# A change to a kernel

A Trainium2 kernel in raw Bass. Each change is traced through the code before it is run; then its result is given, and at the end why.

## The inputs

From the reference program:

~~~python
D_MODEL = 1024
BATCH = 1
SEQ = 1024
DEPTH = 1
D_MIX = D_MODEL
HEAD_DIM = 64
D_HYENA = D_MIX // 2
D_FOURIER = D_MIX - D_HYENA
N_HYENA_HEADS = D_HYENA // HEAD_DIM
N_FOURIER_GROUPS = D_FOURIER // HEAD_DIM
N_MIX_HEADS = N_HYENA_HEADS + N_FOURIER_GROUPS
D_IN_PROJ = 3 * D_HYENA + D_FOURIER
SHORT_CONV = 3
FILTER_EMB = 33
FILTER_BANDS = (FILTER_EMB - 1) // 2
FILTER_ORDER = 64
N_INNER_MLPS = 2
DECAY_FAST_PCT = 0.3
DECAY_SLOW_PCT = 1.5
DECAY_TARGET = 1e-2
N_GROUPS = 4
EXPERTS_PER_GROUP = 8
N_EXPERTS = N_GROUPS * EXPERTS_PER_GROUP
TOP_K = 2
D_EXPERT = D_MODEL // 2
MOE_BLOCK = 128
EPS = 1e-6
CHUNK = 64
BAND_CHUNKS = 9
ATTN_HEADS = 8
ATTN_WIDTH = ATTN_HEADS * HEAD_DIM
POOL_WINDOWS = (2, 4, 8, 16)
POOL_GROUPS = len(POOL_WINDOWS)
POOL_WIDTH = D_MODEL // 2
POOL_GROUP_DIM = POOL_WIDTH // POOL_GROUPS
MAX_REL_DIST = 256
N_REL = 2 * MAX_REL_DIST + 1
D_FF = 2816
CONV_WIDTH = 3
N_BRANCH = 2
_drawn_inputs = setup_inputs
def setup_inputs(seed=0):
    out = dict(first_inputs(seed))
    for name, value in second_inputs(seed + 1).items():
        if name != "x":
            out[name + "_2"] = value
    return out
def setup_inputs(seed=0):
    import zlib
    import numpy as np
    out = dict(_drawn_inputs(seed))
    spreads = {}
    factors = {'f_b_in': 3.695,
     'f_freq': 3.945,
     'b_group': 5.377,
     'b_router': 4.203,
     'b_gate_2': 8.0,
     'rel_bias_2': 6.346,
     'conv_b_2': 6.838}
    for name, (base, spread) in spreads.items():
        noise = np.random.default_rng([zlib.crc32(name.encode()), seed]).standard_normal(out[name].shape)
        drawn = base * np.exp(spread * noise) if base else spread * noise
        out[name] = jnp.asarray(drawn.astype(out[name].dtype))
    for name, factor in factors.items():
        out[name] = (out[name] * factor).astype(out[name].dtype)
    return out
~~~

## The kernel

This version passes the check below. Parts that the changes do not touch are left out, as marked.

~~~python
from contextlib import ExitStack, contextmanager
import numpy as np
import concourse.bass as bass
from concourse import mybir
ALU = mybir.AluOpType
ACT = mybir.ActivationFunctionType
AX_X = mybir.AxisListType.X
F32 = mybir.dt.float32
I32 = mybir.dt.int32
F32R = mybir.dt.float32r
P = 128
SEQ = 1024
D = 1024
TT = SEQ // P
KT = D // P
BANK = 512
# ... lines 17 to 25 left out
JT = HALF // P
# ... lines 27 to 38 left out
UNIT = 2 * D
OWN_SLOTS = 9
RAW_SLOTS = OWN_SLOTS + TT * D // UNIT
SPLIT_SLOTS = 4
# ... lines 43 to 65 left out
WINDOWS = (2, 4, 8, 16)
# ... lines 67 to 88 left out
        self.sem = sem
# ... lines 90 to 103 left out
class SplitRing:
    def __init__(self, nc, m, mem, name, slots, shape, raw, raw_in=None, first_raw=None, parts=None):
        self.nc = nc
        self.raw = raw
        self.first_raw = first_raw or raw
        self.high_part, self.rest_part = parts or [mem.enter_context(nc.sbuf_tensor(f"{name}_{part}", [P, slots] + shape, F32R))
                                                   for part in ("high", "rest")]
        self.raw_in = raw_in or [m.sem(f"{name}_raw_in{s}") for s in range(slots)]
        self.high_done = [m.sem(f"{name}_high_done{s}") for s in range(slots)]
        self.rest_done = [m.sem(f"{name}_rest_done{s}") for s in range(slots)]
# ... lines 114 to 116 left out
    def load(self, engine, s, use, source, first=False):
# ... lines 118 to 120 left out
    def high(self, act, s, use, first=False):
        act.wait_ge(self.raw_in[s], (use + 1) * 16)
        if not first:
            act.wait_ge(self.used[s], use)
        self.nc.scalar.activation(self.high_part[:, s], self.place(s, use), ACT.Copy).then_inc(self.high_done[s], 1)
    def rest(self, dve, s, use):
        dve.wait_ge(self.high_done[s], use + 1)
        self.nc.vector.tensor_tensor(self.rest_part[:, s], self.place(s, use), self.high_part[:, s].bitcast(F32), ALU.subtract) \
            .then_inc(self.rest_done[s], 1)
# ... lines 130 to 133 left out
class WideProduct:
# ... lines 135 to 137 left out
        self.nc, self.xT, self.weight, self.raw, self.ps = nc, xT, weight, raw, ps
# ... lines 139 to 156 left out
        self.nc.scalar.activation(self.x[0][:, t % 2, :, :], self.xT[:, :, t * P:(t + 1) * P], ACT.Copy) \
            .then_inc(self.x_high, 1)
    def tile_rest(self, dve, t):
        dve.wait_ge(self.x_high, t + 1)
        self.nc.vector.tensor_tensor(self.x[1][:, t % 2, :, :], self.xT[:, :, t * P:(t + 1) * P],
                                     self.x[0][:, t % 2, :, :].bitcast(F32), ALU.subtract).then_inc(self.x_rest, 1)
    def tile_product(self, pe, t, free, count, between=None):
        pe.wait_ge(self.x_rest, t + 1)
        if t >= 2:
            pe.wait_ge(free, count)
        for k in range(KT):
            if t == 0:
                pe.wait_ge(self.w_rest, k + 1)
            if k == KT - 2 and between is not None:
                between()
            for half in range(2):
                cols = slice(half * BANK, (half + 1) * BANK)
                last = product(self.nc, self.ps[:, t % 2, half, :], (self.x[0][:, t % 2, k, :], self.x[1][:, t % 2, k, :]),
                               (self.w[0][:, k, cols], self.w[1][:, k, cols]), start=(k == 0), stop=(k == KT - 1))
        last.then_inc(self.done, 1)
def residue(n):
    return n // JT + 2 * (n // 2 % 2)
def quarter_rows(A, n, a):
    rows = A["half_tables"][n, a * 2 * P:(a + 1) * 2 * P, 0:QUART]
    return rows.rearrange("(p s) f -> p s f", s=2)
class Filter:
    def __init__(self, nc, m, mem):
        assert 2 * F_ORDER == P
        self.size = mem.enter_context(nc.sbuf_tensor("filter_size", [P, D_HYENA], F32))
        self.w_out = mem.enter_context(nc.sbuf_tensor("f_w_out", [P, 2 * D_HYENA], F32))
# ... lines 187 to 209 left out
def project_first(nc, m, A, hT, filt):
    with ExitStack() as mem:
        sem = m.sem
        S = 2
        PAIRS = 3
# ... lines 215 to 219 left out
        ps = mem.enter_context(nc.psum_tensor("proj_ps", [P, PAIRS, 2, BANK], F32))
# ... lines 221 to 239 left out
        high_done = sem("norm1_high_done")
        out_done = sem("norm1_out_done")
# ... lines 242 to 280 left out
        def _(pe):
            def product_part(c, half, ks):
                cols = slice(half * BANK, (half + 1) * BANK)
# ... lines 284 to 496 left out
def transform_mixes(nc, m, A, filt):
    with ExitStack() as mem:
        def sb(name, shape, dt=F32):
            return mem.enter_context(nc.sbuf_tensor(name, shape, dt))
        sem = m.sem
        SLOTS = 4
# ... lines 503 to 511 left out
        ps = mem.enter_context(nc.psum_tensor("mix_ps", [P, 8, BANK], F32))
# ... lines 513 to 551 left out
        mixed = sem("mix_mixed")
# ... lines 553 to 559 left out
        normed = sem("head_normed0")
# ... lines 561 to 905 left out
        sem = m.sem
# ... lines 907 to 917 left out
        raw = m.K[:].rearrange("p a b f c -> p (a b f c)").rearrange("p (n c) -> p n c", c=SEQ)
# ... lines 919 to 936 left out
        normed = sem("head_normed")
# ... lines 938 to 948 left out
        hT_done = sem("norm2_hT_done")
# ... lines 950 to 1022 left out
            def turn(t):
                pe.wait_ge(added, t + 1)
                if t:
                    pe.wait_ge(hT_done, t)
                else:
                    pe.wait_ge(normed, 2 * KT)
                for k in range(KT):
                    last = nc.tensor.transpose(ps_t[:, k // 4, k % 4 * P:(k % 4 + 1) * P], m.res[:, t, k:D:KT], m.ident[:])
                last.then_inc(turned, 1)
# ... lines 1032 to 1212 left out
        self.before = sb("before", [P, P])
# ... lines 1214 to 1217 left out
        self.count = sb("count_row", [P, CAP])
# ... lines 1219 to 1221 left out
        self.loaded = m.sem("router_in")
# ... lines 1223 to 1236 left out
        self.up = A["w_up"][0].rearrange("e (p k) n -> e p (k n)", p=P)
# ... lines 1238 to 1251 left out
        self.raw = [m.early_raw[:, s, :] for s in range(len(self.FIRST))] + [own[:, s, :] for s in order] + [lent[:, s, :] for s in range(RAW_SLOTS - OWN_SLOTS)]
        self.raw_in = m.expert_raw_in
        self.high_done = m.sem("expert_high_done")
        self.rest_done = m.sem("expert_rest_done")
        self.used = m.sem("expert_unit_used")
    def add_parts(self, nc, mem):
        self.high_part = mem.enter_context(nc.sbuf_tensor("expert_high", [P, SPLIT_SLOTS, UNIT], F32R))
        self.rest_part = mem.enter_context(nc.sbuf_tensor("expert_rest", [P, SPLIT_SLOTS, UNIT], F32R))
# ... lines 1260 to 1267 left out
    def high(self, act, n):
        act.wait_ge(self.raw_in[n % RAW_SLOTS], 16 * (n // RAW_SLOTS + 1))
        if n >= SPLIT_SLOTS:
            act.wait_ge(self.used, n - SPLIT_SLOTS + 1)
        self.nc.scalar.activation(self.high_part[:, n % SPLIT_SLOTS, :], self.raw[n % RAW_SLOTS], ACT.Copy) \
            .then_inc(self.high_done, 1)
    def rest(self, dve, n):
        dve.wait_ge(self.high_done, n + 1)
        s = n % SPLIT_SLOTS
        self.nc.vector.tensor_tensor(self.rest_part[:, s, :], self.raw[n % RAW_SLOTS],
                                     self.high_part[:, s, :].bitcast(F32), ALU.subtract).then_inc(self.rest_done, 1)
# ... lines 1279 to 1286 left out
class Rows:
    SLOTS = 3
# ... lines 1289 to 1300 left out
        sem = m.sem
        before, idx, limits, ps = router.before, router.idx, router.limits, router.ps
# ... lines 1303 to 1514 left out
def experts(nc, m, A, weights, taken):
    with ExitStack() as mem:
        def sb(name, shape, dt=F32):
            return mem.enter_context(nc.sbuf_tensor(name, shape, dt))
        sem = m.sem
        S = 2
# ... lines 1521 to 1589 left out
        def left(act, s, w):
            nc.scalar.activation(y[:, s, 0:BANK], ps_y[0:CAP, 0, :], ACT.Copy, scale=w).then_inc(y_left, 1)
# ... lines 1592 to 1668 left out
            def turn(b):
                pe.wait_ge(rows_in[b % R], 16 * (b // R + 1))
                if b:
                    pe.wait_ge(x_rest_done, b)
                turn_rows(pe, b % R)
# ... lines 1674 to 1731 left out
        def _(act):
# ... lines 1733 to 1753 left out
            count = over_count(act)
# ... lines 1755 to 1795 left out
        def _(dve):
# ... lines 1797 to 1816 left out
            count = over_count(dve)
# ... lines 1818 to 1872 left out
class SecondBlocks:
    H = KT // 2
    def __init__(self, nc, m):
        self.high_part, self.rest_part = (at_row(nc, m, f"hT3_{part}", row, [P, KT, SEQ], F32R)
                                          for part, row in (("high", 20), ("rest", 28)))
# ... lines 1878 to 1884 left out
    def place(self, given, plain, mixed):
        B = TokenBlocks
        if given in (B.T1, B.T2, B.T3):
# ... lines 1888 to 1890 left out
    def raw(self, given):
        return self.fourth_raw[:] if given == TokenBlocks.T4 else self.place(given, None, self.mixed_raw)
    def high(self, given):
        return self.place(given, self.high_part, self.mixed_high)
    def rest(self, given):
        return self.place(given, self.rest_part, self.mixed_rest)
    def parts(self, given, k):
        return self.high(given)[:, k, :], self.rest(given)[:, k, :]
class SecondPairs:
    PAIRS = [("u", 0), ("u", 2)] + [("g", d) for d in range(KT)] + [("k", c) for c in range(HT)]
    N = len(PAIRS)
    FIRST_GATE, LAST_GATE = PAIRS.index(("g", 0)), PAIRS.index(("g", KT - 1))
    FIRST_KEY = PAIRS.index(("k", 0))
    PLAN = [job for f in range(N) for job in
            [(f, "P1"), (f, "P2")] + ([(f - 1, "P4"), (f - 1, "P3")] if f else []) + [(f, "P6"), (f, "P5"), (f, "P7")]] \
        + [(N - 1, "P4"), (N - 1, "P3")]
    AT = {job: n for n, job in enumerate(PLAN)}
    SUM_OF = {"P5": 0, "P6": 1, "P7": 2, "P3": 3}
    def __init__(self):
        B = TokenBlocks
# ... lines 1911 to 1928 left out
def project_second(nc, m, A, blocks):
    with ExitStack() as mem:
        sem = m.sem
        H = KT // 2
        B = TokenBlocks
        pairs = SecondPairs()
        PAIRS, PLAN, AT, N, SUM_OF = pairs.PAIRS, pairs.PLAN, pairs.AT, pairs.N, pairs.SUM_OF
        JOIN = pairs.joins()
        SLOTS, AHEAD = 5, 4
        ring = m.value_ring
        tile_in = m.combined_rows.tile_in
        PAD = max(WINDOWS)
# ... lines 1941 to 1946 left out
        op_high = at_row(nc, m, "second_op_high", 36, [P, SLOTS, H, P], F32R)
# ... lines 1948 to 1957 left out
        raw = flat[:, 0:4 * D].rearrange("p (u s h k c) -> p u s h k c", u=2, s=2, h=2, k=H)
# ... lines 1959 to 1963 left out
        ps = mem.enter_context(nc.psum_tensor("second_ps", [P, 8, BANK], F32))
# ... lines 1965 to 1967 left out
        normed = sem("final_normed")
# ... lines 1969 to 1971 left out
        out_done = sem("norm3_out_done")
# ... lines 1973 to 1975 left out
        mixed = sem("norm3_mixed")
# ... lines 1977 to 1979 left out
        high_done, rest_done = sem("pair_high_done"), sem("pair_rest_done")
# ... lines 1981 to 1994 left out
        w2 = A["w_in_2"][0].rearrange("(h k p) n -> p h k n", p=P, k=H)
        SUM_ORDER = {"P5": 1, "P6": 2, "P7": 3, "P3": 4}
        MIXED_OF = {B.T1: 3, B.T3: 5, B.T2: 6, B.T4: 8}
        KEPT_OF = [t // 2 if t < 4 else 2 for t in range(TT)]
        POOLED_AT = {AT[1, "P7"]: 0, AT[1, "P3"]: 1, AT[3, "P2"]: 2, AT[3, "P7"]: 3}
# ... lines 2000 to 2006 stand in the diff
        def halves(row):
            return row.rearrange("p (h c) -> p h c", h=2)
        def entry(f, s):
            return 2 * (f - pairs.FIRST_GATE) + s
        def into(f, s, half):
            kind, c = PAIRS[f]
            cols = slice(half * BANK, (half + 1) * BANK)
# ... lines 2014 to 2024 left out
        def _(sp):
# ... lines 2026 to 2088 left out
            sp.wait_ge(joined, JOIN[N - 1, "C11"])
# ... lines 2090 to 2094 left out
            for i in range(3):
                sp.wait_ge(gate_stored[i], 16 * len(range(i, 2 * KT, 3)))
        @block.tensor
# ... lines 2098 to 2114 stand in the diff
                                   ring.parts(k // 2, k % 2), start=(k == 0), stop=(k == KT - 1))
                last.then_inc(v_mm, 1)
            def pool_product(g):
# ... lines 2118 to 2121 left out
                else:
                    pe.wait_ge(pool_scaled, g)
                for half in range(2):
# ... lines 2125 to 2136 stand in the diff
                if f == 0 and name in ("P6", "P5", "P7", "P4"):
                    pe.wait_ge(block_rest, ("P6", "P5", "P7", "P4").index(name) + 1)
                if name == "P1" and f >= 2:
                    pe.wait_ge(corner_out, f - 1)
                if name == "P2" and f >= 2:
# ... lines 2142 to 2156 left out
        def _(act):
# ... lines 2158 to 2166 left out
            def value_leaves(t):
                act.wait_ge(v_mm, t + 1)
                if t >= 4:
                    act.wait_ge(v_stored[t % 4], 16)
                nc.scalar.activation(v_rows[:, t % 4, :], ps[:, 6 + t % 2, :], ACT.Copy).then_inc(v_out, 1)
            def high(n):
                if n >= len(PLAN):
                    return
                f, name = PLAN[n]
                if name in SUM_OF:
                    act.wait_ge(sums_done, 4 * f + SUM_ORDER[name])
                else:
                    act.wait_ge(w_in[f % 2], 64 * (f // 2 + 1))
                if n >= SLOTS:
                    act.wait_ge(used, n - SLOTS + 1)
                nc.scalar.activation(op_high[:, n % SLOTS], operand(f, name), ACT.Copy).then_inc(high_done, 1)
# ... lines 2183 to 2213 left out
            for t in range(TT + 2):
# ... lines 2215 to 2218 left out
                if 1 <= t <= TT:
                    act.wait_ge(squared[0], min(t + 1, TT))
                    square(1, t - 1)
# ... lines 2222 to 2229 stand in the diff
                value_leaves(t)
            block_split(0, B.T2)
            block_split(1, B.T1)
            for n, (f, name) in enumerate(PLAN):
                high(n + AHEAD)
# ... lines 2235 to 2265 left out
        def _(dve):
# ... lines 2267 to 2286 left out
            def whole(place, k, tokens):
                rows, cols = slice(k, k + H), slice(tokens, tokens + BANK)
# ... lines 2289 to 2318 left out
            def rest(n):
                if n >= len(PLAN):
                    return
                f, name = PLAN[n]
                dve.wait_ge(high_done, n + 1)
                nc.vector.tensor_tensor(op_rest[:, n % SLOTS], operand(f, name), op_high[:, n % SLOTS].bitcast(F32), ALU.subtract) \
                    .then_inc(rest_done, 1)
# ... lines 2326 to 2328 left out
            def free(f, s):
# ... lines 2330 to 2338 left out
            def join(f, name):
                s, half, part, product_name, count = {"C11": (0, 0, part1, "P2", 1), "C12": (0, 1, part2, "P3", 2),
# ... lines 2341 to 2409 left out
def band_attention(nc, m, A):
    with ExitStack() as mem:
        def sb(name, shape, dt=F32):
            return mem.enter_context(nc.sbuf_tensor(name, shape, dt))
        sem = m.sem
        R = 3
        ITEMS = [(i, c) for i in reversed(range(TT)) for c in range(HT)]
        N = len(ITEMS)
# ... lines 2418 to 2455 left out
        PER_BANK = BANK // P
# ... lines 2457 to 2476 left out
            def turn(n):
                nk = key_tiles(ITEMS[n][0])
                for at in range(2 * nk):
                    h, j = at // nk, at % nk
                    if j == 0:
                        pe.wait_ge(exp_done, 2 * n + h + 1)
                    if at % PER_BANK == 0 and n:
                        pe.wait_ge(probT_done, copies_before(n - 1) + min(at // PER_BANK + 1, copies(n - 1)))
                    last = nc.tensor.transpose(ps_p[:, at * P:(at + 1) * P], score[:, n % R, h, j * P:(j + 1) * P], m.ident[:])
                    if at % PER_BANK == PER_BANK - 1 or at == 2 * nk - 1:
                        last.then_inc(turned, 1)
# ... lines 2488 to 2513 left out
        def _(act):
# ... lines 2515 to 2519 left out
            def leave(n, b):
                tiles = slice(b * PER_BANK, min((b + 1) * PER_BANK, 2 * key_tiles(ITEMS[n][0])))
# ... lines 2522 to 2592 left out
class Branches:
    S = 2
# ... lines 2595 to 2611 left out
def gated_mix(nc, m, A):
    with ExitStack() as mem:
        sem = m.sem
        own = m.branches
        S, G = own.S, own.GATE_SLOTS
        w_high = at_row(nc, m, "branch_w_high", 41, [P, 2, S, HT, P], F32R)
        data_high, data_rest = (m.att_high, m.pool_high), (m.att_rest, m.pool_rest)
        ps = mem.enter_context(nc.psum_tensor("branches_ps", [P, 2, S, 2, BANK], F32))
# ... lines 2620 to 2623 left out
        mixed = sem("branches_mixed")
# ... lines 2625 to 2639 left out
        def _(pe):
            for d in range(KT):
                for n, s in enumerate(BRANCHES):
# ... lines 2643 to 2647 left out
                    for half in reversed(range(2)):
                        cols = slice(half * BANK, (half + 1) * BANK)
# ... lines 2650 to 2667 left out
        def _(dve):
# ... lines 2669 to 2673 left out
            def mix(d):
                def halves(data):
                    return data.rearrange("p (h c) -> p h c", h=2)
                gate, row = own.gate[:, d % G], halves(m.mixT[:, d, :])
                dve.wait_ge(own.gate_in[d % G], 16 * (d // G + 1))
                dve.wait_ge(branch_mm, S * d + 1)
                nc.vector.tensor_tensor(halves(gate[:, 1, :]), halves(gate[:, 1, :]), ps[:, d % 2, 1], ALU.mult) \
                    .then_inc(pool_gated, 1)
                dve.wait_ge(branch_mm, S * d + 2)
                nc.vector.tensor_tensor(row, halves(gate[:, 0, :]), ps[:, d % 2, 0], ALU.mult).then_inc(att_gated, 1)
                dve.wait_ge(pool_gated, d + 1)
                dve.wait_ge(att_gated, d + 1)
                nc.vector.tensor_tensor(row, row, halves(gate[:, 1, :]), ALU.add).then_inc(mixed, 1)
# ... lines 2687 to 2695 left out
class PostNorm:
# ... lines 2697 to 2699 left out
        self.res = res
# ... lines 2701 to 2710 left out
        self.left_psum = m.sem(f"{name}_left_psum")
# ... lines 2712 to 2720 left out
    def vector_part(self, nc, dve, m, t, ps, res_in, res=None):
        res = self.res[:, t, :] if res is None else res
        if t == 0:
            dve.wait_ge(self.gamma_in, 16)
        dve.wait_ge(res_in, 16)
        dve.wait_ge(self.rms_done, t + 1)
        nc.vector.reciprocal(self.rstd[:, t:t + 1], self.rms[:, t:t + 1]).then_inc(self.rstd_done, 1)
        dve.wait_ge(self.rstd_done, t + 1)
        nc.vector.scalar_tensor_tensor(out=self.scaled[:, t % 2, :].rearrange("p (h c) -> p h c", h=2), in0=ps,
                                       scalar=self.rstd[:, t:t + 1],
                                       in1=self.gamma[:].rearrange("p (h c) -> p h c", h=2),
                                       op0=ALU.mult, op1=ALU.mult).then_inc(self.left_psum, 1)
        dve.wait_ge(self.left_psum, t + 1)
        nc.vector.tensor_tensor(res, res, self.scaled[:, t % 2, :], ALU.add) \
            .then_inc(self.added, 1)
def mix_output(nc, m, A, raw, blocks, up):
    with ExitStack() as mem:
        sem = m.sem
        norm = PostNorm(nc, m, mem, "mix_post", m.res)
        ps = mem.enter_context(nc.psum_tensor("w_o_ps", [P, 2, 2, BANK], F32))
        ps_t = mem.enter_context(nc.psum_tensor("norm4_ps", [P, 2, KT, P], F32))
        wide = WideProduct(nc, m, mem, "w_o", m.mixT, A["w_o_2"][0], raw, m.w_o_in, ps)
        sums, rms, rstd = (mem.enter_context(nc.sbuf_tensor(f"norm4_{part}", [P, TT], F32)) for part in ("sums", "rms", "rstd"))
        scaled = mem.enter_context(nc.sbuf_tensor("norm4_scaled", [P, 2, D], F32))
# ... lines 2745 to 2748 left out
        turned = sem("norm4_turned")
        hT_done = sem("norm4_hT_done")
        kept = [sem(f"res_kept{i}") for i in range(3)]
        KEPT_OF = [0] * 4 + [1] * 2 + [2] * 2
        res_tile_in = [sem(f"mix_res_in{t}") for t in range(TT)]
        block = mem.enter_context(nc.Block())
        @block.sync
        def _(sp):
            sp.dma_start(norm.gamma[:], A["norm_mix_post_2"].to_broadcast([P, D])).then_inc(norm.gamma_in, 16)
            for t in range(TT):
                sp.wait_ge(wide.w_rest, t + 1)
                sp.dma_start(m.res[:, t, :], m.res_dram[t * P:(t + 1) * P, :]).then_inc(res_tile_in[t], 16)
            for t in range(TT):
                sp.wait_ge(norm.added, t + 1)
# ... lines 2763 to 2770 left out
        def _(pool):
            (a11, a12), (a21, a22) = [[up.raw[:, 0, s, h] for h in range(2)] for s in range(2)]
            pool.wait_ge(up.loaded[0], 64)
            pool.wait_ge(kept[1], 32)
            pool.wait_ge(scaled_done, 6)
            nc.gpsimd.tensor_tensor(up.sums[:, 0], a21, a22, ALU.add).then_inc(blocks.sums_done, 1)
            pool.wait_ge(blocks.sums_done, 1)
            nc.gpsimd.tensor_tensor(up.sums[:, 1], up.sums[:, 0], a11, ALU.subtract).then_inc(blocks.sums_done, 1)
            nc.gpsimd.tensor_tensor(up.sums[:, 2], a11, a21, ALU.subtract).then_inc(blocks.sums_done, 1)
            pool.wait_ge(blocks.sums_done, 2)
            nc.gpsimd.tensor_tensor(up.sums[:, 3], a12, up.sums[:, 1], ALU.subtract).then_inc(blocks.sums_done, 1)
        @block.tensor
        def _(pe):
            def turn(t):
                pe.wait_ge(scaled_done, t + 1)
                if t >= 2:
                    pe.wait_ge(hT_done, t - 1)
                for k in range(KT):
                    last = nc.tensor.transpose(ps_t[:, t % 2, k, :], scaled[:, t % 2, k * P:(k + 1) * P], m.ident[:])
                last.then_inc(turned, 1)
            for t in range(TT):
                wide.tile_product(pe, t, norm.left_psum, t - 1, between=None if t == 0 else lambda: turn(t - 1))
            turn(TT - 1)
        @block.scalar
        def _(act):
            def second_norm(t):
                act.wait_ge(norm.added, t + 1)
                act.wait_ge(norm.squared, t + 1)
                nc.scalar.activation(norm.squares[:], m.res[:, t, :], ACT.Square, accum_out=sums[:, t:t + 1]) \
                    .then_inc(squared, 1)
                act.wait_ge(squared, t + 1)
                nc.scalar.activation(rms[:, t:t + 1], sums[:, t:t + 1], ACT.Sqrt, bias=m.eps[:], scale=1.0 / D) \
                    .then_inc(rms_done, 1)
            wide.tile_high(act, 0)
            for k in range(KT):
                wide.weight_high(act, k)
            wide.tile_high(act, 1)
            for t in range(TT):
                act.wait_ge(wide.done, t + 1)
                if t + 2 < TT:
                    wide.tile_high(act, t + 2)
# ... lines 2812 to 2825 stand in the diff
            gamma = m.params[:, at:at + KT].unsqueeze(2).to_broadcast([P, KT, P])
            def normed(t):
                dve.wait_ge(rms_done, t + 1)
                nc.vector.reciprocal(rstd[:, t:t + 1], rms[:, t:t + 1]).then_inc(rstd_done, 1)
                dve.wait_ge(rstd_done, t + 1)
                if t >= 2:
                    dve.wait_ge(turned, t - 1)
                nc.vector.tensor_scalar(scaled[:, t % 2, :], m.res[:, t, :], rstd[:, t:t + 1], None, ALU.mult) \
                    .then_inc(scaled_done, 1)
            def turn_out(t):
                dve.wait_ge(turned, t + 1)
                dve.wait_ge(wide.x_rest, t + 1)
                nc.vector.tensor_tensor(m.mixT[:, :, t * P:(t + 1) * P], ps_t[:, t % 2, :, :], gamma, ALU.mult) \
                    .then_inc(hT_done, 1)
            def operand_rest(n):
                dve.wait_ge(blocks.op_high_done, n + 1)
                nc.vector.tensor_tensor(blocks.op_rest[:, n], up.raw[:, 0, 0, n], blocks.op_high[:, n].bitcast(F32),
                                        ALU.subtract).then_inc(blocks.op_rest_done, 1)
            def mix(i, steps):
                dve.wait_ge(hT_done, TT // 2 + i + 1)
                blocks.mix(dve, i, steps)
            B = TokenBlocks
            wide.tile_rest(dve, 0)
            for k in range(KT):
                wide.weight_rest(dve, k)
            wide.tile_rest(dve, 1)
# ... lines 2852 to 2875 stand in the diff
        H = KT // 2
        self.mixed_at = nc.sbuf_base + -nc.sbuf_base % 32
        self.mixed_raw = mem.enter_context(nc.sbuf_tensor("mixed_blocks", [P, 3, H, BANK], F32))
        self.high_done = m.sem("blocks_high_done")
        self.rest_done = m.sem("blocks_rest_done")
        self.mixed = m.sem("blocks_mixed")
        high_at = self.mixed_at + 3 * H * BANK * 4
        self.high_part = nc.alloc_sbuf_tensor_at("blocks_high", [P, 7, H, BANK], F32R, offset=high_at)
        op_at = high_at + 7 * H * BANK * 4
        self.op_high, self.op_rest = (
            nc.alloc_sbuf_tensor_at(f"up_operand_{part}", [P, self.OPERANDS, H, P], F32R,
                                    offset=op_at + i * self.OPERANDS * H * P * 4) for i, part in enumerate(("high", "rest")))
        self.op_high_done, self.op_rest_done = m.sem("up_operand_high_done"), m.sem("up_operand_rest_done")
        self.sums_done = m.sem("up_sums_done")
        self.plain_rest = nc.alloc_sbuf_tensor_at("plain_blocks_rest", [P, KT, SEQ], F32R, offset=m.mix_at)
        self.mixed_rest = nc.alloc_sbuf_tensor_at("mixed_blocks_rest", [P, 3, H, BANK], F32R, offset=self.mixed_at)
    def add_parts(self, nc, mem):
        mem.enter_context(nc.sbuf_tensor("blocks_room", [P, 7, KT // 2, BANK], F32R))
        mem.enter_context(nc.sbuf_tensor("up_operand_room", [P, 2, self.OPERANDS, KT // 2, P], F32R))
    def place(self, given, plain, mixed):
        H = KT // 2
        if given in (self.T1, self.T2, self.T3):
            return mixed[:, (self.T1, self.T2, self.T3).index(given)]
        k, tokens = {self.B11: (0, 0), self.B21: (H, 0), self.T4: (0, BANK), self.B22: (H, BANK)}[given]
        return plain[:, k:k + H, tokens:tokens + BANK]
    def raw(self, given):
        return self.place(given, self.m.mixT, self.mixed_raw)
    def rest_part(self, given):
        return self.place(given, self.plain_rest, self.mixed_rest)
    def high(self, act, given):
        if given in self.MIXED_AT:
            act.wait_ge(self.mixed, self.MIXED_AT[given])
        self.nc.scalar.activation(self.high_part[:, self.HIGH_AT[given]], self.raw(given), ACT.Copy).then_inc(self.high_done, 1)
    def rest(self, dve, given):
# ... lines 2910 to 2915 stand in the diff
        H, nc = KT // 2, self.nc
        early, late = slice(i * P, (i + 1) * P), slice(BANK + i * P, BANK + (i + 1) * P)
        b11, b21 = self.m.mixT[:, 0:H, early], self.m.mixT[:, H:KT, early]
        b12, b22 = self.m.mixT[:, 0:H, late], self.m.mixT[:, H:KT, late]
        t1, t2, t3 = (self.mixed_raw[:, n, :, early] for n in range(3))
        for step in steps:
            if step == self.T1:
                nc.vector.tensor_tensor(t1, b12, b11, ALU.subtract).then_inc(self.mixed, 1)
            if step == self.T3:
                nc.vector.tensor_tensor(t3, b22, b12, ALU.subtract).then_inc(self.mixed, 1)
            if step == self.T2:
                dve.wait_ge(self.mixed, 4 * i + 1)
                nc.vector.tensor_tensor(t2, b22, t1, ALU.subtract).then_inc(self.mixed, 1)
            if step == self.T4:
                dve.wait_ge(self.mixed, 4 * i + 3)
                nc.vector.tensor_tensor(b12, b21, t2, ALU.subtract).then_inc(self.mixed, 1)
class UpWeights:
    def __init__(self, nc, m, A):
        self.raw = m.res[:].rearrange("p t d -> p (t d)")[:, 0:4 * D] \
            .rearrange("p (u s h k c) -> p u s h k c", u=2, s=2, h=2, k=KT // 2)
        self.loaded = [m.sem(f"up_w_in{u}") for u in range(2)]
# ... lines 2937 to 2943 left out
def ffn_up(nc, m, A, blocks, up, pieces):
    with ExitStack() as mem:
        def sb(name, shape, dt=F32):
            return mem.enter_context(nc.sbuf_tensor(name, shape, dt))
        sem = m.sem
        H = KT // 2
        SLOTS = TokenBlocks.OPERANDS
# ... lines 2951 to 2953 left out
        raw, w_in = up.raw, up.loaded
# ... lines 2955 to 2957 left out
        op_high, op_rest = blocks.op_high, blocks.op_rest
# ... lines 2959 to 2964 left out
        ps = mem.enter_context(nc.psum_tensor("up_ps", [P, 8, BANK], F32))
        sums_done, high_done, rest_done = blocks.sums_done, blocks.op_high_done, blocks.op_rest_done
# ... lines 2967 to 2979 left out
        PLAN = [(f, name) for f in range(FT) for name in NAMES]
        AT = {job: n for n, job in enumerate(PLAN)}
        GIVEN = {"P1": TokenBlocks.B11, "P2": TokenBlocks.B21, "P3": TokenBlocks.B22, "P4": TokenBlocks.T4,
                 "P5": TokenBlocks.T1, "P6": TokenBlocks.T2, "P7": TokenBlocks.T3}
        SUM_OF = {"P5": 0, "P6": 1, "P7": 2, "P3": 3}
# ... lines 2985 to 2996 left out
        def _(sp):
# ... lines 2998 to 3001 left out
            for f in range(FT):
# ... lines 3003 to 3007 left out
                if f == FT - 1:
                    sp.wait_ge(rest_done, len(PLAN))
# ... lines 3010 to 3013 left out
                        pieces.load(sp, n)
            for i in range(2):
# ... lines 3016 to 3021 stand in the diff
                if f:
                    pool.wait_ge(sums_done, 4 * f)
                    pool.wait_ge(rest_done, AT[f - 1, "P5"] + 1)
# ... lines 3025 to 3027 left out
                if f:
                    pool.wait_ge(rest_done, AT[f - 1, "P7"] + 1)
                nc.gpsimd.tensor_tensor(sums[:, 2], a11, a21, ALU.subtract).then_inc(sums_done, 1)
                pool.wait_ge(sums_done, 4 * f + 2)
                if f:
                    pool.wait_ge(rest_done, AT[f - 1, "P3"] + 1)
                nc.gpsimd.tensor_tensor(sums[:, 3], a12, sums[:, 1], ALU.subtract).then_inc(sums_done, 1)
        @block.tensor
        def _(pe):
            for n, (f, name) in enumerate(PLAN):
                pe.wait_ge(rest_done, n + 1)
                if n >= 8:
                    f_then, name_then = PLAN[n - 8]
                    if name_then == "P1":
                        pe.wait_ge(first_kept, f_then + 1)
                    else:
# ... lines 3044 to 3050 stand in the diff
                                   start=(k == 0), stop=(k == H - 1))
                last.then_inc(used, 1)
        @block.scalar
        def _(act):
            def high(n):
                if n >= len(PLAN):
                    return
                f, name = PLAN[n]
                if name in SUM_OF:
                    act.wait_ge(sums_done, 4 * f + SUM_OF[name] + 1)
                else:
                    act.wait_ge(w_in[f % 2], 64 * (f // 2 + 1))
                if n >= SLOTS:
                    act.wait_ge(used, n - SLOTS + 1)
                nc.scalar.activation(op_high[:, n % SLOTS], operand(n), ACT.Copy).then_inc(high_done, 1)
# ... lines 3066 to 3095 left out
        def _(dve):
            def rest(f, name):
                n = AT[f, name] + AHEAD
                if n < len(PLAN):
                    rest_of(n)
            def rest_of(n):
                dve.wait_ge(high_done, n + 1)
                nc.vector.tensor_tensor(op_rest[:, n % SLOTS], operand(n), op_high[:, n % SLOTS].bitcast(F32), ALU.subtract) \
                    .then_inc(rest_done, 1)
# ... lines 3105 to 3116 left out
            def gated(f):
                dve.wait_ge(gelu, f + 1)
                dve.wait_ge(value_far, f + 1)
# ... lines 3120 to 3127 stand in the diff
                    blocks.rest(dve, n)
            for f in range(FT):
                rest(f, "P1")
                rest(f, "P2")
# ... lines 3132 to 3156 left out
class DownPieces:
    SLOTS = 6
    HALF_F = FT // 2
    PRODUCTS = ("P1", "P5", "P6", "P3", "P7", "P2", "P4")
    PLAN = [(name, j) for name in PRODUCTS for j in range(FT // 2)]
    AT = {job: n for n, job in enumerate(PLAN)}
# ... lines 3163 to 3166 left out
        self.raw = m.res[:, 0:self.SLOTS, :].rearrange("p s (o c) -> p s o c", o=2)
        self.loaded = [m.sem(f"down_raw_in{s}") for s in range(self.SLOTS)]
# ... lines 3169 to 3183 left out
def ffn_down(nc, m, A, pieces):
    with ExitStack() as mem:
        def sb(name, shape, dt=F32):
            return mem.enter_context(nc.sbuf_tensor(name, shape, dt))
        sem = m.sem
        S = 6
        R, FH, PLAN, AT = pieces.SLOTS, pieces.HALF_F, pieces.PLAN, pieces.AT
        QUAD = 4
        N = len(PLAN)
        early = sb("down_early", [P, QUAD, 2, BANK])
        late = sb("down_late", [P, QUAD, BANK])
        chain = sb("down_chain", [P, FH, 2, BANK])
        norm = PostNorm(nc, m, mem, "ffn_post", None)
        late_sums, late_bias = sb("late_sums", [P, 2, QUAD]), sb("late_bias", [P, QUAD])
        high = sb("down_high", [P, S, 2, BANK], F32R)
        rest = sb("down_rest", [P, S, 2, BANK], F32R)
        res = sb("final_res", [P, TT, D])
        ps = mem.enter_context(nc.psum_tensor("down_ps", [P, 2, QUAD, BANK], F32))
        raw = pieces.raw
# ... lines 3203 to 3205 left out
        high_done, rest_done = sem("down_high_done"), sem("down_rest_done")
# ... lines 3207 to 3212 left out
        res_in = [sem(f"final_res_in{i}") for i in range(2)]
# ... lines 3214 to 3230 left out
        def left(name):
            return FH * (pieces.PRODUCTS.index(name) + 1) - 1 + S
# ... lines 3233 to 3375 left out
        def _(dve):
# ... lines 3377 to 3427 left out
            for n, (name, j) in enumerate(PLAN):
# ... lines 3429 to 3432 left out
                nc.vector.tensor_tensor(rest[:, n % S, :, :], operand(n), high[:, n % S, :, :].bitcast(F32), ALU.subtract) \
                    .then_inc(rest_done, 1)
# ... lines 3435 to 3438 left out
                if n == left("P3"):
                    dve.wait_ge(kept, 3)
                    join("P3", early[:, :, 1, :])
                if n == left("P7"):
                    join("P7", late[:])
                if n == left("P7") + 3:
                    dve.wait_ge(norm.gamma_in, 16)
                    dve.wait_ge(late_squared, QUAD)
                    nc.vector.tensor_tensor(late[:], late[:], norm.gamma[:, BANK:D].unsqueeze(1).to_broadcast([P, QUAD, BANK]),
# ... lines 3448 to 3457 stand in the diff
            for q in range(QUAD):
                t = QUAD + q
                rstd = norm.rstd[:, t:t + 1]
                tile_done(dve, q)
                dve.wait_ge(norm.rms_done, t + 1)
                nc.vector.reciprocal(rstd, norm.rms[:, t:t + 1]).then_inc(norm.rstd_done, 1)
                dve.wait_ge(norm.rstd_done, t + 1)
                nc.vector.scalar_tensor_tensor(out=norm.scaled[:, t % 2, 0:BANK], in0=bank("P4")[:, q, :], scalar=rstd,
                                               in1=norm.gamma[:, 0:BANK], op0=ALU.mult, op1=ALU.mult).then_inc(late_left, 1)
# ... lines 3467 to 3469 left out
                nc.vector.tensor_tensor(res[:, t, 0:BANK], res[:, t, 0:BANK], norm.scaled[:, t % 2, 0:BANK], ALU.add) \
                    .then_inc(norm.added, 1)
def second_block(nc, m, A, section):
# ... lines 3473 to 3478 left out
    with ExitStack() as mem:
# ... lines 3480 to 3485 left out
        m.values = lambda t: m.v_late[:, t - HT, :] if t >= HT else m.v_early[:, t, :]
# ... lines 3487 to 3501 left out
        blocks, up = TokenBlocks(nc, m, mem), UpWeights(nc, m, A)
# ... lines 3503 to 3535 left out
        self.sem = nc.alloc_semaphore
# ... lines 3537 to 3543 left out
        self.res = sb("res", [P, TT, D])
# ... lines 3545 to 3560 left out
        def sem(name):
            made.append(nc.alloc_semaphore(name))
            return made[-1]
        self.sem = sem
        yield
        self.sem = whole
        nc.clear_and_free_semaphores(made)
        nc.all_engine_barrier()
def _tables():
# ... lines 3570 to 3593 left out
    count = np.minimum(np.arange(max(WINDOWS))[None, :] + 1, np.array(WINDOWS)[:, None])
    edge = np.broadcast_to(np.array(WINDOWS)[:, None] / count, (P, len(WINDOWS), max(WINDOWS)))
    before = np.triu(np.ones((P, P)), 1)
# ... lines 3597 to 3603 left out
def _laid_out(inputs):
# ... lines 3605 to 3611 left out
    def cols(v):
# ... lines 3613 to 3639 left out
~~~

## The check

Each version is built for the chip and then run in the instruction-level simulator with its race detector on. The run must end, and the outputs must be finite and agree with the reference within bounds. A version can fail by a data race, a semaphore race, a deadlock, NaN or inf, wrong values, a read of memory that it has not written, or a refusal by the build. The simulator fills memory that was never written with NaN and refuses most reads of bytes that still belong to an earlier tile. The race detector takes semaphore waits and drains, with what follows from them, as order. Queue order serves between TensorE's matmuls and transposes, except in the row-tile case below; on another engine it does not order a compute instruction's write after an earlier compute instruction's read, whatever the distance. It also counts as data races, when nothing orders them, two engines on one PSUM bank and 32-partition quadrant, reads included; two matmuls from different row tiles of one tiling mode into one bank and quadrant; and two Pool instructions in which different Q7 cores both read or both write the same 16 partitions, the cores being counted from each operand's start partition. A wait on an engine's compute instruction covers its earlier compute instructions. Most reads of SBUF or PSUM bytes last written under another tensor's name are refused, padding included.

## Change 1, to the kernel above

~~~diff
--- before.py
+++ after.py
@@ -2000,7 +2000,7 @@
         POOL_MM_AT = {AT[2, "P2"]: 0, AT[2, "P5"]: 1, AT[2, "P3"]: 2, AT[4, "P2"]: 3}
         POOL_SCALED_AT = {AT[1, "P3"]: 0, AT[3, "P1"]: 1, AT[3, "P5"]: 2, AT[3, "P3"]: 3}
         def turn_ps(t):
-            return ps[:, 2 * (t % 2):2 * (t % 2) + 2, :].rearrange("p q (k c) -> p q k c", c=P)
+            return ps[:, 2 * (t % 3):2 * (t % 3) + 2, :].rearrange("p q (k c) -> p q k c", c=P)
         def bank(f, name):
             first = {"P1": 0, "P6": 0, "P7": 0, "P4": 0, "P2": 2, "P5": 4, "P3": 4}[name]
             return ps[:, first + f % 2, :]
@@ -2098,17 +2098,19 @@
         def _(pe):
             def turn(t):
                 pe.wait_ge(scaled_done, t + 1)
-                if t >= 2:
-                    pe.wait_ge(out_done, t - 1)
+                if t >= 3:
+                    pe.wait_ge(out_done, t - 2)
                 for k in range(KT):
                     last = nc.tensor.transpose(turn_ps(t)[:, k // 4, k % 4, :], scaled[t % 2][:, k * P:(k + 1) * P], m.ident[:])
                 last.then_inc(turned, 1)
-            def values(t):
+            def values(t, between=None):
                 here = slice(t * P, (t + 1) * P)
                 pe.wait_ge(out_done, t + 1)
                 if t >= 2:
                     pe.wait_ge(v_out, t - 1)
                 for k in range(KT):
+                    if between is not None and k == H:
+                        turn(between)
                     if t == 0 and k % 2 == 0:
                         ring.arrived(pe, k // 2, 0)
                     last = product(nc, ps[:, 6 + t % 2, :], (blocks.high_part[:, k, here], blocks.rest_part[:, k, here]),
@@ -2125,12 +2127,13 @@
                     last = nc.tensor.matmul(ps[:, 6 + half, :], w_g[:, g, :],
                                             u[:, g, PAD + half * BANK:PAD + (half + 1) * BANK], start=True, stop=True)
                 last.then_inc(pool_mm, 1)
+            turned_behind = {0: (2,), 1: (3, 4), 2: (5,), 3: (6,)}
             for t in range(2):
                 turn(t)
             for t in range(TT):
-                values(t)
-                if t + 2 < TT:
-                    turn(t + 2)
+                values(t, between=TT - 1 if t == 4 else None)
+                for late in turned_behind.get(t, ()):
+                    turn(late)
             for n, (f, name) in enumerate(PLAN):
                 s, given = n % SLOTS, pairs.GIVEN[name]
                 pe.wait_ge(rest_done, n + 1)
@@ -2222,8 +2225,10 @@
                 if t >= 2:
                     act.wait_ge(turned, t - 1)
                     nc.scalar.activation(blocks.tile(blocks.high_part, t - 2), turn_ps(t - 2), ACT.Copy).then_inc(hT_high_done, 1)
-                if t >= 4:
+                if 4 <= t < TT:
                     value_leaves(t - 4)
+            for t in range(4, 6):
+                value_leaves(t)
             for n in range(AHEAD):
                 high(n)
             for t in range(TT - 2, TT):
@@ -2812,14 +2817,15 @@
                 if t:
                     act.wait_ge(squared, t)
                 norm.scalar_part(nc, act, m, t, ps[:, t % 2, :, :])
-                if t == TT - 1:
-                    act.wait_ge(up.loaded[0], 64)
-                    nc.scalar.activation(blocks.op_high[:, 0], up.raw[:, 0, 0, 0], ACT.Copy).then_inc(blocks.op_high_done, 1)
+                second_norm(t)
+                if t == TT - 3:
                     act.wait_ge(hT_done, TT // 2)
                     blocks.high(act, TokenBlocks.B11)
-                second_norm(t)
-            nc.scalar.activation(blocks.op_high[:, 1], up.raw[:, 0, 0, 1], ACT.Copy).then_inc(blocks.op_high_done, 1)
-            blocks.high(act, TokenBlocks.B21)
+                    blocks.high(act, TokenBlocks.B21)
+                if t == TT - 2:
+                    act.wait_ge(up.loaded[0], 64)
+                    for n in range(2):
+                        nc.scalar.activation(blocks.op_high[:, n], up.raw[:, 0, 0, n], ACT.Copy).then_inc(blocks.op_high_done, 1)
         @block.vector
         def _(dve):
             at, _ = COLS["norm_ffn_pre_2"]
@@ -2852,24 +2858,31 @@
             for t in range(TT):
                 if t + 2 < TT:
                     wide.tile_rest(dve, t + 2)
+                if t < TT - 1:
+                    norm.vector_part(nc, dve, m, t, ps[:, t % 2, :, :], res_in=res_tile_in[t])
+                    normed(t)
                 if t:
                     turn_out(t - 1)
-                norm.vector_part(nc, dve, m, t, ps[:, t % 2, :, :], res_in=res_tile_in[t])
-                if t > TT // 2:
-                    mix(t - 1 - TT // 2, (B.T1, B.T3))
-                normed(t)
-                if t > TT // 2:
-                    mix(t - 1 - TT // 2, (B.T2, B.T4))
-            for n in range(2):
-                operand_rest(n)
+                if TT // 2 < t < TT - 1:
+                    mix(t - 1 - TT // 2, (B.T1, B.T3, B.T2, B.T4))
+            blocks.strip_rest(dve, B.B11, range(0, 2), mixed=8)
+            blocks.strip_rest(dve, B.B21, range(0, 2), mixed=8)
+            mix(2, (B.T1,))
+            blocks.strip_rest(dve, B.B11, range(2, 3), mixed=9)
+            norm.vector_part(nc, dve, m, TT - 1, ps[:, (TT - 1) % 2, :, :], res_in=res_tile_in[TT - 1])
+            mix(2, (B.T3,))
+            operand_rest(0)
+            normed(TT - 1)
+            mix(2, (B.T2, B.T4))
             turn_out(TT - 1)
-            mix(TT // 2 - 1, (B.T1,))
-            dve.wait_ge(blocks.mixed, B.MIXED_AT[B.T1])
-            blocks.rest(dve, B.B11)
+            mix(3, (B.T1,))
+            blocks.strip_rest(dve, B.B11, range(3, 4), mixed=13)
+            operand_rest(1)
 class TokenBlocks:
     ORDER = B11, B21, T2, T1, T3, T4, B22 = range(7)
     HIGH_AT = {B11: 5, B21: 6, T2: 2, T1: 3, T3: 4, T4: 0, B22: 1}
     OPERANDS = 10
+    STRIPS = 5
     MIXED_AT = {T1: 4 * (TT // 2 - 1) + 1, T3: 4 * (TT // 2 - 1) + 2, T2: 4 * (TT // 2 - 1) + 3, T4: 4 * (TT // 2)}
     def __init__(self, nc, m, mem):
         self.nc, self.m = nc, m
@@ -2910,6 +2923,15 @@
         dve.wait_ge(self.high_done, given + 1)
         self.nc.vector.tensor_tensor(self.rest_part(given), self.raw(given),
                                      self.high_part[:, self.HIGH_AT[given]].bitcast(F32), ALU.subtract).then_inc(self.rest_done, 1)
+    def strip_rest(self, dve, given, tiles, mixed):
+        cols = slice(tiles.start * P, tiles.stop * P)
+        dve.wait_ge(self.high_done, given + 1)
+        dve.wait_ge(self.mixed, mixed)
+        self.nc.vector.tensor_tensor(self.rest_part(given)[:, :, cols], self.raw(given)[:, :, cols],
+                                     self.high_part[:, self.HIGH_AT[given], :, cols].bitcast(F32),
+                                     ALU.subtract).then_inc(self.rest_done, 1)
+    def rest_ready(self, engine, given):
+        engine.wait_ge(self.rest_done, given + self.STRIPS - 1)
     def parts(self, given, k):
         return self.high_part[:, self.HIGH_AT[given], k, :], self.rest_part(given)[:, k, :]
     def mix(self, dve, i, steps):
@@ -3016,6 +3038,7 @@
                 sp.wait_ge(stored[i], 16 * (FT // 2 - i))
         @block.gpsimd
         def _(pool):
+            blocks.rest_ready(pool, TokenBlocks.B22)
             for f in range(1, FT):
                 (a11, a12), (a21, a22) = [[raw[:, f % 2, s, h] for h in range(2)] for s in range(2)]
                 pool.wait_ge(w_in[f % 2], 64 * (f // 2 + 1))
@@ -3044,7 +3067,7 @@
                         joined_to(pe, f_then, READ_BY[name_then])
                 s, given = n % SLOTS, GIVEN[name]
                 if f == 0:
-                    pe.wait_ge(blocks.rest_done, given + 1)
+                    blocks.rest_ready(pe, given)
                 for k in range(H):
                     last = product(nc, bank(f, name), (op_high[:, s, k, :], op_rest[:, s, k, :]),
                                    blocks.parts(given, k),
@@ -3120,8 +3143,7 @@
                 nc.vector.tensor_tensor(value[:, f % 2, :], value[:, f % 2, :], gate[:], ALU.mult).then_inc(prod, 1)
             B = TokenBlocks
             blocks.mix(dve, TT // 2 - 1, (B.T3, B.T2, B.T4))
-            dve.wait_ge(blocks.mixed, B.MIXED_AT[B.T4])
-            blocks.rest(dve, B.B21)
+            blocks.strip_rest(dve, B.B21, range(2, 4), mixed=B.MIXED_AT[B.T4])
             for n in range(DONE, AHEAD):
                 rest_of(n)
                 if n < len(TokenBlocks.ORDER):
@@ -3448,10 +3470,9 @@
                                             ALU.mult).then_inc(late_scaled, 1)
                 if n == left("P2"):
                     join("P2", early[:, :, 0, :])
-                for t in range(QUAD):
-                    if n == left("P2") + 2 + t:
-                        norm.vector_part(nc, dve, m, t, early[:, t, :, :], res=res[:, t, :], res_in=res_in[0])
-            for t in range(N - 1 - left("P2") - 1, QUAD):
+                if n == left("P2") + 2:
+                    norm.vector_part(nc, dve, m, 0, early[:, 0, :, :], res=res[:, 0, :], res_in=res_in[0])
+            for t in range(1, QUAD):
                 norm.vector_part(nc, dve, m, t, early[:, t, :, :], res=res[:, t, :], res_in=res_in[0])
             dve.wait_ge(res_in[1], 16)
             dve.wait_ge(late_scaled, 1)
~~~

### Trace

1. Hunks in diff order.
   - `turn_ps` goes from `t % 2` to `t % 3`: PSUM banks 0-5 of `second_ps`.
   - PE `turn` waits `out_done` at `t - 2` from t = 3. `values` can run a `turn` at k = 4, and `turned_behind` reorders the turns.
   - Act: `value_leaves(4)` and `(5)` leave the tile loop.
   - `mix_output` act: `blocks.high` of B11 and B21 moves to t = 5, and `op_high` 0 and 1 move to t = 6.
   - `mix_output` DVE: reordered, with `strip_rest` pieces.
   - `TokenBlocks`: `STRIPS = 5`, `strip_rest`, `rest_ready`.
   - `ffn_up`: Pool and PE use `rest_ready`, and DVE does the last B21 strip.
   - `ffn_down`: `vector_part` of tiles 1-3 moves behind the loop.

2. Turn banks. Tiles 0,1,2 take banks 0-1, 2-3, 4-5, and tile 3 takes 0-1 again. `turn(3)` waits `out_done` 1, so tile 0 has left; `turn(7)` waits 5, so tile 4 has left banks 2-3. Values use banks 6 and 7, so a turn in the middle of `values(4)` (bank 6) clears no written-bits of that sum. `bank(f, name)` spans banks 0-5, but its products follow `values(7)`, which waited `out_done` 8. The DVE line incrementing `out_done` is left out.

3. Does the new order lock? PE runs turn 0, turn 1, values 0, turn 2, values 1, turn 3, turn 4, values 2, turn 5, values 3, turn 6, first half of values 4, turn 7. Act at t = 6 needs `turned` 5 (turn 4), then `value_leaves(2)` needs `v_mm` 3 (values 2). At t = 7 it needs turn 5, then values 3. At t = 8 it needs turn 6, and at t = 9 turn 7. Only after that does it need `v_mm` 5. `values(4)` wants `v_out` 3, given at t = 6. If `value_leaves(4)` had stayed at t = 8, it would stand before t = 9; moving it removes that. No cycle appears in the printed waits.

4. DVE order in `mix_output`. At iteration t come `tile_rest(t+2)`, `vector_part(t)`, `normed(t)`, `turn_out(t-1)`. `normed(t)` needs `rms_done` t+1 from `second_norm(t)`, which needs `added` t+1, just given. PE `turn(t-1)` needs `scaled_done` t and `hT_done` t-2, both from earlier iterations. At t = 7 only `turn_out(6)` runs. The strips want `high_done` 1 and 2, from act at t = 5, which wants `hT_done` 4 from DVE at t = 4. This proceeds.

5. Mix counts. Iterations 5 and 6 run `mix(0)` and `mix(1)`: `mixed` 8. Strips of tiles 0-1 wait 8, so T1's read of b11 and T4's read of b21 are over before the in-place write under `plain_blocks_rest`. `mix(2, T1)` gives 9 and the strip of tile 2 waits 9. T3, T2, T4 give 10, 11, 12, with T2 waiting 9 and T4 waiting 11. `mix(3, T1)` gives 13 and the last B11 strip waits 13. In `ffn_up` three more give 16, and B21's tiles 2-3 wait 16. Every raw reader is covered.

6. `rest_done` counts. B11 gets increments 1, 3, 4 and B21 gets 2, 5. `rest_ready` asks `given + 4`: B11 4, B21 5, T2 6, B22 10. Those match five strips plus five whole blocks. Pool's wait for 10 precedes f = 1 work. B22's rest needs only f = 0 operands if `AHEAD` covers n = 6, and that constant is left out.

7. What bytes do the earlier act writes hit? `high_at = self.mixed_at + 3 * H * BANK * 4` begins right behind `mixed_blocks`. `high_part` is placed with `alloc_sbuf_tensor_at`, which takes no stack room, and the room comes only in `add_parts`. `blocks` already exists when `mix_output` opens its own `mem`, so its stack tensors start about there. Slots are 4*512*4 = 8192 bytes. B11 is slot 5, bytes 40960-49151 past `high_at`; B21 is slot 6, 49152-57343. `op_high` starts at 57344, with 2048 bytes per operand.

8. What does `mix_output` keep there? `PostNorm` comes first. `gamma` is 4 KiB and `scaled[:, t % 2, :]` 8 KiB; `squares` takes a D-wide row, 4 KiB. That is about 16 KiB and some small columns. `WideProduct` follows. Its `x` parts are two of 8 KiB. Its `w` parts, indexed `self.w[0][:, k, cols]` over eight k and 1024 columns, are two of 32 KiB. With `x` first, `w` spans about 32-96 KiB; with `w` first, about 16-80 KiB. Either way 40-60 KiB is inside `w`. The allocation lines (139 to 156) are left out, so this assumes the parts come from the passed `mem`. Separate room is implausible: 96 KiB for blocks and operands, 104 KiB here, 24 KiB mixed and 64 KiB for `res` and `mixT` exceed the roughly 208 KiB usable that the Trainium skill's SBUF page gives.

9. Who reads `w`, and until when? `tile_product(t)` reads all of `w` for every t, up to t = 7. The removed code wrote B11 and `op_high[:, 0]` in the branch `t == TT - 1`, after `act.wait_ge(wide.done, 8)`, when no product remained. The new branch `t == TT - 3` has waited only `wide.done` 6. Its other waits are `squared`, `norm.added` 6, `norm.squared` and `hT_done` 4. None covers products 6 or 7. `tile_high(7)` is issued in the same iteration, so product 7 reads `w` afterwards. The `op_high` writes at t = 6 hold `wide.done` 7, again short of product 7.

10. Could a hidden order save it? `up.loaded[0]` concerns `m.res` rows only, and B11's write does not wait on it. Act writes slot 5 while PE reads that row of `w`, two engines with no edge. The DVE's `operand_rest(0)` does follow `rms_done` 8, so it is safe.

11. Act waits `loaded[0]` before tile 7's `scalar_part`. If the load needed `added` 8, that would hang; those SP lines (2763 to 2770) are left out, so this stays open.

12. `ffn_down`: tile 0 runs at `left("P2") + 2`, tiles 1-3 behind the loop, before the late half. Each tile once, in order, with the same counts for `rms_done` and `added`. Between them stands `rest` work.

13. Weighing. PSUM rotation, strip counts and mix order close. The fault ranked first is the act writes of `high_part` slots 5 and 6 at t = 5, and of `op_high` at t = 6, over `w` parts that products 6 and 7 still read. It would be met as an unordered ScalarE write against TensorE reads. The same overlap could also show as a refused read under another name, or as wrong values, but the race should come first. The remaining doubt is the unseen placement of `w`. The forecast is a data race.

Verdict before the run: it fails with a data race (chance of passing: 36 in 100).

### Result

The version failed with a data race.

~~~text
RaceCondition: Single-core race (core 0)
WRITE(blocks_high_15179) without proper synchronization with prior op READ(w_o_w_high) which is PE instruction #7280, but this WRITE is only synchronized with PE instructions through #7244.
Prior Instruction I-15635 :  PE Matmult out=[dt.float32@w_o_ps_set+512:[[2048, 128], [1, 512]]] in=[dt.float32r@w_o_w_high_set+5632:[[8192, 128], [1, 512]], dt.float32r@w_o_x_rest_set+640:[[2048, 128], [1, 128]]] start_tensor_calc=False stop_tensor_calc=False tile_size=(128, 128) tile_position=(0, 0) 
Current Instruction I-15825 : ACT Activation wait:S[norm4_hT_done]>=4 out=[dt.float32r@blocks_high_15179_set+10240:[[14336, 128], [1, 2048]]] in=[dt.float32@mixT2_49_set:[[8192, 128], [1024, 4], [1, 512]], 0, 1, 0] func=ActivationFunctionType.Copy  update:S[blocks_high_done]++1
~~~

## Trying a fix

Steps 7 to 9 of the trace found this fault. The write at `blocks_high` +10240 elements is slot 5, B11; the unordered read at `w_o_w_high` +5632 is k = 5, second half, and `w_o_x_rest` +640 marks an even tile, so product 6. Act had waited only `wide.done` 6.

~~~diff
--- before.py
+++ after.py
@@ -2818,13 +2818,12 @@
                     act.wait_ge(squared, t)
                 norm.scalar_part(nc, act, m, t, ps[:, t % 2, :, :])
-                second_norm(t)
-                if t == TT - 3:
+                if t == TT - 1:
                     act.wait_ge(hT_done, TT // 2)
                     blocks.high(act, TokenBlocks.B11)
                     blocks.high(act, TokenBlocks.B21)
-                if t == TT - 2:
                     act.wait_ge(up.loaded[0], 64)
                     for n in range(2):
                         nc.scalar.activation(blocks.op_high[:, n], up.raw[:, 0, 0, n], ACT.Copy).then_inc(blocks.op_high_done, 1)
+                second_norm(t)
         @block.vector
         def _(dve):
~~~

All four act writes now follow `wide.done` 8, so no product still reads the overlapped parts. DVE strips wait for these copies, but product 7 needs only `x_rest` 8, `left_psum` 6 and turn 6, all given earlier, and `second_norm(7)` comes after them, so no cycle appears. The counts stay. The new risk is B21 or operand 1 landing on a tensor still used by tile 7, whose exact place is left out, or a second fault hidden elsewhere in the change. Chance of passing: 77 in 100.

The patched version passed the check.

The run confirms that the reported race is gone and that the new order ends in the simulator; it was not run on a chip. This is a cure. It gives up the part of the change that copied B11 and B21 beside products 6 and 7 and the first two operands beside product 7, and the first DVE strips now wait behind product 7. The patch also mended the `op_high` writes; no run tested that part alone.

## Why change 1 failed

The deciding rule is the checker's: a wait on an engine's compute instruction covers that one and its earlier compute instructions, so `wide.done` 6 says nothing of later products. Before the change, `wide.done` 8 stood ahead of all these ScalarE writes. The Trainium skill's overview calls unsynchronised access by independent engines a real hazard. A chip could feed block data into products 6 and 7 as weights, so it is harmed too (not run).

The trace in hindsight. The forecast was right, and step 9 decided it. Step 8 rested on the left-out allocation of `w` and gave two layouts. The message fits the one with `w` first, near 16 KiB: with `w` near 32 KiB, row 5 would start at 52 KiB, past slot 5. The second fault that step 9 names, `op_high` at t = 6 behind `wide.done` 7, was never reported by itself; the patched version moves those writes to t = 7. Step 11's doubt about `up.loaded[0]` is set aside and not answered: the patched version waits for it after tile 7's `scalar_part`, as the kernel did before the change. The `AHEAD` doubt in step 6 and the unseen `out_done` line in step 2 close for the simulator, since the patch leaves those parts alone and the run passes.

To carry over. When a write into a tensor placed by fixed offset is moved earlier, work out which bytes of the still-live tensors it covers, and check that the write is ordered, by a wait or an explicit drain or by what follows from them, after the last access to those bytes (here a matmul of product 7), not merely after the latest finished tile.
